# A change to a kernel

A Trainium2 kernel in raw Bass. Each change is traced through the code before it is run; then its result is given, and at the end why.

## The inputs

From the reference program:

~~~python
D_MODEL = 1024
BATCH = 1
SEQ = 512
DEPTH = 2
ROPE_THETA = 500000.0
NORM_EPS = 1e-6
Q_BLOCK = 128
NEG_INF = -1e30
MLA_HEADS = 8
MLA_Q_RANK = 256
MLA_KV_RANK = 128
MLA_NOPE_DIM = 64
MLA_ROPE_DIM = 32
MLA_V_DIM = 64
MLA_QK_DIM = MLA_NOPE_DIM + MLA_ROPE_DIM
NSA_HEADS = 8
NSA_KV_HEADS = 2
NSA_GROUP = NSA_HEADS // NSA_KV_HEADS
NSA_HEAD_DIM = 64
NSA_ROT_DIM = NSA_HEAD_DIM // 4
NSA_BRANCHES = 3
CMP_LEN = 32
CMP_STRIDE = 16
CMP_HIDDEN = 128
SLC_LEN = 64
SLC_TOPK = 16
WINDOW = 512
FORCE_SCORE = 1e6
D_MIX = MLA_HEADS * MLA_V_DIM + NSA_HEADS * NSA_HEAD_DIM
D_FF = 2816
CONV_WIDTH = 3
IN_SPLITS = (MLA_Q_RANK, MLA_KV_RANK, MLA_ROPE_DIM, NSA_HEADS * NSA_HEAD_DIM,
             NSA_BRANCHES * 2 * NSA_KV_HEADS * NSA_HEAD_DIM, NSA_HEADS * NSA_BRANCHES)
IN_COLS = sum(IN_SPLITS)
SPLIT_POINTS = tuple(int(v) for v in np.cumsum(IN_SPLITS)[:-1])
kernel_name = 'hybrid_mla_nsa_convffn'
_drawn_inputs = setup_inputs
def setup_inputs(seed: int = 0) -> dict:
    key = jax.random.key(seed)
    ks = jax.random.split(key, 20)
    def nrm(k, shape, scale):
        return jax.random.normal(k, shape, jnp.float32) * scale
    return {
        'x': nrm(ks[0], (BATCH, SEQ, D_MODEL), 1.0),
        'attn_norm': 1.0 + nrm(ks[1], (DEPTH, D_MODEL), 0.02),
        'w_in': nrm(ks[2], (DEPTH, D_MODEL, IN_COLS), D_MODEL ** -0.5),
        'mla_q_norm': 1.0 + nrm(ks[3], (DEPTH, MLA_Q_RANK), 0.02),
        'mla_kv_norm': 1.0 + nrm(ks[4], (DEPTH, MLA_KV_RANK), 0.02),
        'mla_w_uq': nrm(ks[5], (DEPTH, MLA_Q_RANK, MLA_HEADS * MLA_QK_DIM), MLA_Q_RANK ** -0.5),
        'mla_w_ukv': nrm(ks[6], (DEPTH, MLA_KV_RANK, MLA_HEADS * (MLA_NOPE_DIM + MLA_V_DIM)), MLA_KV_RANK ** -0.5),
        'nsa_gate_bias': nrm(ks[7], (DEPTH, NSA_HEADS * NSA_BRANCHES), 0.02),
        'nsa_cmp_pos': nrm(ks[8], (DEPTH, 2, CMP_LEN, NSA_HEAD_DIM), 0.1),
        'nsa_cmp_w1': nrm(ks[9], (DEPTH, 2, CMP_LEN * NSA_HEAD_DIM, CMP_HIDDEN), (CMP_LEN * NSA_HEAD_DIM) ** -0.5),
        'nsa_cmp_b1': nrm(ks[10], (DEPTH, 2, CMP_HIDDEN), 0.02),
        'nsa_cmp_w2': nrm(ks[11], (DEPTH, 2, CMP_HIDDEN, NSA_HEAD_DIM), CMP_HIDDEN ** -0.5),
        'w_out': nrm(ks[12], (DEPTH, D_MIX, D_MODEL), D_MIX ** -0.5),
        'ffn_norm': 1.0 + nrm(ks[13], (DEPTH, D_MODEL), 0.02),
        'ffn_w_up': nrm(ks[14], (DEPTH, D_MODEL, 2 * D_FF), D_MODEL ** -0.5),
        'ffn_conv_w': nrm(ks[15], (DEPTH, CONV_WIDTH, 2 * D_FF), CONV_WIDTH ** -0.5),
        'ffn_conv_b': nrm(ks[16], (DEPTH, 2 * D_FF), 0.02),
        'ffn_w_down': nrm(ks[17], (DEPTH, D_FF, D_MODEL), D_FF ** -0.5),
        'final_norm': 1.0 + nrm(ks[18], (D_MODEL,), 0.02),
    }
def setup_inputs(seed=0):
    import zlib
    import numpy as np
    out = dict(_drawn_inputs(seed))
    spreads = {}
    factors = {'attn_norm': 6.397,
     'mla_q_norm': 8.0,
     'mla_kv_norm': 8.0,
     'nsa_gate_bias': 8.0,
     'nsa_cmp_b1': 8.0,
     'ffn_conv_b': 2.718,
     'final_norm': 8.37,
     'ffn_norm': 3.126}
    for name, (base, spread) in spreads.items():
        noise = np.random.default_rng([zlib.crc32(name.encode()), seed]).standard_normal(out[name].shape)
        drawn = base * np.exp(spread * noise) if base else spread * noise
        out[name] = __import__('jax').numpy.asarray(drawn.astype(out[name].dtype))
    for name, factor in factors.items():
        out[name] = (out[name] * factor).astype(out[name].dtype)
    return out
~~~

## The kernel

This version passes the check below. Parts that the changes do not touch are left out, as marked.

~~~python
from contextlib import ExitStack
import numpy as np
import concourse.bass as bass
from concourse import mybir
F32 = mybir.dt.float32
F32R = mybir.dt.float32r
BF16 = mybir.dt.bfloat16
ALU = mybir.AluOpType
ACT = mybir.ActivationFunctionType
AX = mybir.AxisListType.X
P = 128
D = 1024
S = 512
L = 2
T = S // P
KD = D // P
# ... lines 17 to 19 left out
H = 8
QR, KVR, ROPE, NOPE, VD = 256, 128, 32, 64, 64
QK = NOPE + ROPE
HD = 64
ROT = HD // 4
G = 2
BR = 3
GROUP = H // G
CLEN, CSTRIDE, CHID = 32, 16, 128
NC = (S - CLEN) // CSTRIDE + 1
NCP = NC + 1
# ... lines 31 to 35 left out
COL_GATE = COL_KV + BR * 2 * G * HD
# ... lines 37 to 40 left out
MT = CLEN * HD // P
LAT = 3
KP_LAST = (1, 2, 3, 0)
CMP_COLS = 2 * NCP
# ... lines 45 to 55 stand in the diff
C_END = C_B1 + 2
SLOTS = 4
POS_WIN = 2
POS_UKV = POS_WIN + CH * KD // 2
POS_UQ = POS_UKV + 1
POS_CMP = POS_UQ + 2
POS_WOUT = -(-(POS_CMP + 4) // SLOTS) * SLOTS
POS_UP = POS_WOUT + KD
# ... lines 64 to 67 left out
assert POS_WOUT % SLOTS == 0 and POS_UP % SLOTS == 0 and POS_DOWN % SLOTS == 0
RAW_POS = [p for p in range(POS_WIN, POS_END) if not POS_CMP + 4 <= p < POS_WOUT]
# ... lines 70 to 72 left out
CMP_POS = list(range(POS_CMP, POS_CMP + 4))
LOADS_PER_SLOT = [sum(p % SLOTS == s for p in RAW_POS) for s in range(SLOTS)]
ITEMS = [("c", 0), ("c", 1), ("k", 0), ("q", 0), ("q", 1), ("q", 2), ("q", 3), ("k", 1)]
NI = len(ITEMS)
QK_STEPS = U_MLA - T
# ... lines 78 to 83 stand in the diff
    "hi_done": len(SPLIT_POS), "lo_done": len(SPLIT_POS), "split_used": len(USED_POS), "cmp_used": 4,
    "win_acc": CH * (T - 1), "pj_act": CH * T // 2, "pj_dve": CH * T // 2,
    "lat_sq": 1, "lat_ready": 1, "kpe_ready": 1, "lat_tp": 4, "cols_tp": 1, "lat_hi": 4,
    "lat_lo": 3, "kpe_lo": 1, "cols_ready": 1,
    "q_roped": 1, "k_roped": 1, "gate_in": 1, "gate_exp": 1, "gates_ready": 1,
    "v_acc": T, "v_ready": T, "qk_acc": 3 * H // 2, "qf_done": H, "qh_done": H, "kh_done": H // 2, "q_ready": H,
    "kl_done": H // 2,
    "sc_done": U, "max_done": U, "exp_done": U, "p_done": U, "t_done": U, "pt_done": U, "pv_done": U // 2,
# ... lines 92 to 100 left out
def at(s, l, n):
    return l * PER_LAYER[s.name] + (n + CREDIT.get(s.name, 0))
# ... lines 103 to 149 left out
def hybrid_layers(nc, a, out):
    with ExitStack() as ctx:
# ... lines 152 to 160 left out
        ht_hi = sb("ht_hi", [P, KD, S], F32R)
        ht_lo = sb("ht_lo", [P, KD, S], F32R)
# ... lines 163 to 168 left out
        ident_b = sb("ident_b", [P, P], BF16)
        causal = sb("causal", [P, P])
        causal_b = sb("causal_b", [P, P], BF16)
# ... lines 172 to 191 left out
        gate_e = sb("gate_e", [P, T, H * BR])
        gates = sb("gates", [P, T, H * BR])
        hid = sb("hid", [P, 2, G, NCP])
        hid_b = sb("hid_b", [P, 2])
        v_cmp = sb("v_cmp", [P, G, HD])
# ... lines 197 to 202 left out
        qs = sb("qs", [P, 8, S], F32R, attn)
        ks = sb("ks", [P, 8, S], F32R, attn)
        vm = sb("vm", [P, T, H * VD], F32, attn)
# ... lines 206 to 218 left out
        kc_hi, kc_lo = [b[:, :, P - NCP:P] for b in (kcz_hi, kcz_lo)]
# ... lines 220 to 222 left out
        scp = vm[:, 0:2, :].rearrange("p a (t h c) -> p (a t) h c", t=T // 2, h=H)
# ... lines 224 to 230 left out
        ps = ctx.enter_context(nc.psum_tensor("ps", [P, 8, S], F32))
# ... lines 232 to 240 left out
        lo_done = sem("lo_done")
# ... lines 242 to 257 left out
        gate_in = sem("gate_in")
        gate_exp = sem("gate_exp")
# ... lines 260 to 266 left out
        q_ready = sem("q_ready")
        kl_done = sem("kl_done")
        sc_done = sem("sc_done")
        max_done = sem("max_done")
        exp_done = sem("exp_done")
        p_done = sem("p_done")
        t_done = sem("t_done")
        pt_done = sem("pt_done")
# ... lines 275 to 279 left out
        k_twice = sem("k_twice")
        it_dve = sem("it_dve")
# ... lines 282 to 290 left out
        kch_done = sem("kch_done")
        kvc_ready = sem("kvc_ready")
        cs_acc = sem("cs_acc")
        cs_out = sem("cs_out")
        cs_back = sem("cs_back")
        cs_in = sem("cs_in")
        cs_max = sem("cs_max")
        cs_sub = sem("cs_sub")
        cs_exp = sem("cs_exp")
# ... lines 300 to 302 left out
        pct_ready = sem("pct_ready")
# ... lines 304 to 320 left out
        act_chain = ctx.enter_context(nc.semaphore("act_chain"))
# ... lines 322 to 388 left out
        def split(l, pos, turn=0):
            return at(lo_done, l, nth(SPLIT_POS, pos) + turn)
        def used(l, pos, turn=0):
# ... lines 392 to 406 left out
        def split_hi(act, l, pos, turn=0, turns=0):
# ... lines 408 to 411 left out
            else:
                act.wait_ge(split_used, at(split_used, l, back * len(USED_POS) + nth(USED_POS, prev) + turn))
# ... lines 414 to 416 left out
        def split_lo(dve, l, pos, turn=0):
            dve.wait_ge(hi_done, at(hi_done, l, nth(SPLIT_POS, pos) + turn))
# ... lines 419 to 421 left out
            last.then_inc(lo_done, 1)
# ... lines 423 to 425 left out
        def unit(u):
            i, n = ORDER[u % T], u // T
            if u < U_MLA:
                return i, n, 0
            n -= U_MLA // T
            return i, H // 2 + n // 2, n % 2
        def pt_half(u):
            return pts[(u // 2) % 2]
        def half_blocks(u):
            return max(unit(u)[0], unit(u - 1)[0]) + 1
        def pair_done(pair):
# ... lines 437 to 446 stand in the diff
            tt = nc.gpsimd.tensor_tensor
            def rotate(t, v, heads):
                c = rope[:, t, 0:ROT].unsqueeze(1).broadcast_to([P, heads, ROT])
                s = rope[:, t, ROT:2 * ROT].rearrange("p (a b) -> p a b", a=2).unsqueeze(1)\
                    .broadcast_to([P, heads, 2, ROT // 2])
                m0, m1 = tmp_pool[:, 0, 0:heads, :], tmp_pool[:, 1, 0:heads, :]
                tt(m0, v, c, ALU.mult)
                swapped = v.rearrange("p h (a b) -> p h a b", a=2)[:, :, ::-1, :]
                tt(m1.rearrange("p h (a b) -> p h a b", a=2), swapped, s, ALU.mult).then_inc(pool_chain, 1)
                pool.wait_ge(pool_chain, ch.next())
                return tt(v, m0, m1, ALU.add)
            with pool.Fori(0, L) as l:
# ... lines 459 to 461 left out
                pool.dma_start(norm_g[:, :], a["attn_norm"][bass.ds(l, 1), :].broadcast_to([P, D])).then_inc(g_loaded, 16)
# ... lines 463 to 481 left out
                tt(gate_e[:, :, :], proj[:, :, COL_GATE:COLS],
                   gate_b[:, :].unsqueeze(1).broadcast_to([P, T, H * BR]), ALU.add).then_inc(gate_in, 1)
# ... lines 484 to 501 left out
                tt(gelu_t, hid_flat, hid_flat, ALU.mult).then_inc(pool_chain, 1)
# ... lines 503 to 506 left out
                tt(gelu_t, gelu_t, hid_flat, ALU.mult).then_inc(pool_chain, 1)
# ... lines 508 to 515 left out
                def twice(g):
                    pool.wait_ge(it_dve, at(it_dve, l, ITEMS.index(("k", g)) + 1))
# ... lines 518 to 522 left out
                    last.then_inc(k_twice, 1)
                twice(0)
                pool.wait_ge(k_twice, at(k_twice, l, 1))
                pool.wait_ge(cs_max, at(cs_max, l, 1))
                tt(sc3, sc3, wide(0), ALU.subtract).then_inc(cs_sub, 1)
                pool.wait_ge(cs_factor, at(cs_factor, l, 1))
                tt(sc3, sc3, wide(1), ALU.mult).then_inc(pc_done, 1)
# ... lines 530 to 539 left out
        def _(act):
# ... lines 541 to 544 left out
            activate = nc.scalar.activation
            def norm_stats(l, w, t):
                act.wait_ge(x_done, at(x_done, l, w * T + t + 1))
                activate(ps[:, 2 * t:2 * t + 2, :], x[:, t, :].rearrange("p (a n) -> p a n", a=2), ACT.Square,
                                 scale=D ** -0.5, accum_out=ms[:, t:t + 1]).then_inc(act_chain, 1)
                act.wait_ge(act_chain, ch.next())
                activate(sd[:, t:t + 1], ms[:, t:t + 1], ACT.Sqrt, bias=eps[:, :]).then_inc(sd_done, 1)
# ... lines 552 to 558 left out
            with act.Fori(0, L) as l:
# ... lines 560 to 591 left out
                activate(lat_sd[:, :], lat_ms[:, :], ACT.Sqrt, bias=eps[:, :]).then_inc(lat_sq, 1)
# ... lines 593 to 598 left out
                for n in range(3):
                    act.wait_ge(lat_tp, at(lat_tp, l, n + 1))
                    activate(ht_hi[:, LAT + n, :], ps[:, n, :], ACT.Copy).then_inc(lat_hi, 1)
# ... lines 602 to 607 left out
                def q_hi(n):
                    act.wait_ge(qf_done, at(qf_done, l, n + 1))
                    activate(qs[:, 2 * (n % 4), :], qf[:, :], ACT.Copy).then_inc(qh_done, 1)
                def k_hi(pair, bank):
                    act.wait_ge(qk_acc, at(qk_acc, l, 3 * pair + 2))
                    for e in range(2):
                        last = activate(ks[0:NOPE, 4 * (pair % 2) + 2 * e, :], ps[e * NOPE:(e + 1) * NOPE, bank, :], ACT.Copy)
                    last.then_inc(kh_done, 1)
                q_hi(0)
# ... lines 617 to 623 stand in the diff
                    n = (unit(u)[0] + 1) * P
                    act.wait_ge(max_done, at(max_done, l, u + 1))
                    if u >= 3:
                        act.wait_ge(t_done, at(t_done, l, u - 2))
                    sc = score_banks(u)
                    for s in range(2):
                        last = activate(probs[:, u % 3, s, 0:n], sc[:, s, :], ACT.Exp,
                                        bias=nmax[:, u % 4, s:s + 1], accum_out=rsum[:, u % 4, s:s + 1])
                    last.then_inc(exp_done, 1)
                def evac_pt(u):
                    n = (unit(u)[0] + 1) * P
                    act.wait_ge(t_done, at(t_done, l, u + 1))
# ... lines 636 to 642 stand in the diff
                    activate(ht_hi[:, pair, :], ps[:, bank, :], ACT.Copy).then_inc(oh_done, 1)
                def item_hi(n):
                    kind, i = ITEMS[n]
                    act.wait_ge(it_tp, at(it_tp, l, n + 1))
                    for e in range(2):
                        own = halves(e)[0]
                        if kind == "k":
                            ins = activate(ks[own, 2 * (2 * i + e), :], ps[own, 7, :], ACT.Copy)
                        elif kind == "q":
                            ins = activate(qs[own, 2 * i + e, :], ps[own, 7, :], ACT.Copy, scale=HD ** -0.5)
                        else:
                            tok = ps[own, 7, :].rearrange("p (c m two) -> p two m c", two=2, m=MT // 2)
                            for part in range(2):
                                ins = activate(kst[i][0:HD, part * MT // 2:(part + 1) * MT // 2, e * NC:(e + 1) * NC],
# ... lines 657 to 681 stand in the diff
                        kv = HID_STEP.index(s)
                        act.wait_ge(cmp_used, at(cmp_used, l, 2 * kv + 2))
                        activate(hid_rows[:, kv, :], ps[0:CMP_COLS, 7, 0:CHID], ACT.Copy).then_inc(hid_out, 1)
                    if s == HIDT_STEP + 1:
                        act.wait_ge(gelu_in, at(gelu_in, l, 1))
                        activate(gelu_t, gelu_t, ACT.Exp, scale=-2.0 * (2.0 / np.pi) ** 0.5).then_inc(gelu_exp, 1)
                    if s == KVC_STEP:
                        act.wait_ge(kvc_acc, at(kvc_acc, l, 1))
                        act.wait_ge(kcz_ready, at(kcz_ready, l, 1))
                        activate(kc_hi[:, :, :], ps[:, 7, S - G * NCP:S].rearrange("p (g c) -> p g c", g=G), ACT.Copy)\
                            .then_inc(kch_done, 1)
                    if s in CS_STEP:
# ... lines 694 to 706 stand in the diff
                    split_hi(act, l, POS_WOUT + k)
                norm_stats(l, 1, 0)
                norm_stats(l, 1, 1)
# ... lines 710 to 719 left out
                def up_tail(f, fl, pos_turn):
# ... lines 721 to 727 left out
                    activate(silu[:, fl, :], conv[:, fl, 0, :], ACT.Silu).then_inc(silu_done, 1)
# ... lines 729 to 734 left out
                def g_split_hi(k, n, turn=0):
                    act.wait_ge(g_done, at(g_done, l, min(n + 1, FT) + turn))
                    if n >= 2:
                        act.wait_ge(split_used, used(l, POS_DOWN + n - 2, turn))
# ... lines 739 to 758 left out
            for t in range(T):
                act.wait_ge(x_done, at(x_done, L, t + 1))
                ins = activate(ps[:, 2 * t:2 * t + 2, :], x[:, t, :].rearrange("p (a n) -> p a n", a=2), ACT.Square,
                               scale=D ** -0.5, accum_out=ms[:, t:t + 1])
                ins.then_inc(act_chain, 1)
                act.wait_ge(act_chain, L * ch.per_layer + t + 1)
                activate(sd[:, t:t + 1], ms[:, t:t + 1], ACT.Sqrt, bias=eps[:, :]).then_inc(sd_done, 1)
        @block.vector
        def _(dve):
            ch = Steps(0)
            v = nc.vector
            tt, stt = v.tensor_tensor, v.scalar_tensor_tensor
            ch.per_layer = 2 * T + 3 + U_MLA + 2 * U_NSA + 6 + FT
            dve.sem_inc(lo_done, CREDIT["lo_done"])
# ... lines 773 to 777 left out
            v.tensor_copy(ident_b[:, :], ident[:, :]).then_inc(const_ready, 1)
# ... lines 779 to 806 left out
            with dve.Fori(0, L) as l:
# ... lines 808 to 880 left out
                def q_rows(n, bank):
                    dve.wait_ge(qk_acc, at(qk_acc, l, 3 * (n // 2) + (1, 3)[n % 2]))
                    if n >= 1:
                        dve.wait_ge(q_ready, at(q_ready, l, n))
                    tt(qf[:, :], ps[:, bank, :], table[:, :], ALU.mult).then_inc(qf_done, 1)
                def q_lo(n):
                    dve.wait_ge(qh_done, at(qh_done, l, n + 1))
                    i = 2 * (n % 4)
                    tt(qs[:, i + 1, :], qf[:, :], qs[:, i, :].bitcast(F32), ALU.subtract).then_inc(q_ready, 1)
                def k_lo(pair, bank):
                    dve.wait_ge(kh_done, at(kh_done, l, pair + 1))
                    for e in range(2):
                        c = 4 * (pair % 2) + 2 * e
                        last = tt(ks[0:NOPE, c + 1, :], ps[e * NOPE:(e + 1) * NOPE, bank, :], ks[0:NOPE, c, :].bitcast(F32),
                                  ALU.subtract)
                    last.then_inc(kl_done, 1)
# ... lines 897 to 901 left out
                def row_max(u):
                    n = (unit(u)[0] + 1) * P
                    dve.wait_ge(sc_done, at(sc_done, l, u + 1))
                    v.tensor_reduce(nmax[:, u % 4, :], score_banks(u), AX, ALU.max, negate=True)\
                        .then_inc(max_done, 1)
                def scale_probs(u):
                    n = (unit(u)[0] + 1) * P
                    dve.wait_ge(exp_done, at(exp_done, l, u + 1))
                    v.reciprocal(rinv[:, u % 4, :], rsum[:, u % 4, :]).then_inc(dve_chain, 1)
                    dve.wait_ge(dve_chain, ch.next())
                    r = rinv
                    if u >= U_MLA:
                        i, pair, branch = unit(u)
                        c = BR * 2 * (pair - H // 2) + 1 + branch
                        tt(rgate[:, u % 4, :], rinv[:, u % 4, :], gates[:, i, c:c + BR + 1:BR],
                           ALU.mult).then_inc(dve_chain, 1)
                        dve.wait_ge(dve_chain, ch.next())
                        r = rgate
                    for s in range(2):
                        last = v.tensor_scalar(probs[:, u % 3, s, 0:n], probs[:, u % 3, s, 0:n],
                                               r[:, u % 4, s:s + 1], None, ALU.mult)
                    last.then_inc(p_done, 1)
                def out_lo(pair, bank):
                    dve.wait_ge(oh_done, at(oh_done, l, pair + 1))
                    tt(ht_lo[:, pair, :], ps[:, bank, :], ht_hi[:, pair, :].bitcast(F32), ALU.subtract)\
                        .then_inc(ol_done, 1)
                def item_lo(n):
                    kind, i = ITEMS[n]
                    dve.wait_ge(it_act, at(it_act, l, n + 1))
                    for e in range(2):
                        own, other = halves(e)
                        if kind == "k":
                            c = 2 * (2 * i + e)
                            ins = tt(ks[own, c + 1, :], ps[own, 7, :], ks[own, c, :].bitcast(F32), ALU.subtract)
                        elif kind == "q":
                            ins = stt(out=qs[other, 2 * i + e, :], in0=ps[own, 7, :], scalar=HD ** -0.5,
                                      in1=qs[own, 2 * i + e, :].bitcast(F32), op0=ALU.mult, op1=ALU.subtract)
                        else:
                            tok = ps[own, 7, :].rearrange("p (c m two) -> p two m c", two=2, m=MT // 2)
                            for part in range(2):
                                ins = v.tensor_copy(kst[i][HD:P, part * MT // 2:(part + 1) * MT // 2,
                                                           e * NC:(e + 1) * NC], tok[:, 1, :, part:part + NC])
                    ins.then_inc(it_dve, 1)
                def cs_mask(b):
                    t2 = slice(b * T // 2, (b + 1) * T // 2)
                    dve.wait_ge(cs_back, at(cs_back, l, b + 1))
                    tt(scp[:, t2, :, :], ps[:, 7, :].rearrange("p (t h c) -> p t h c", t=T // 2, h=H),
                       cmask[:, t2, :].unsqueeze(2).broadcast_to([P, T // 2, H, NCP]), ALU.add).then_inc(cs_in, 1)
# ... lines 950 to 952 left out
                def cs_scale():
                    dve.wait_ge(cs_exp, at(cs_exp, l, 1))
# ... lines 955 to 957 left out
                    dve.wait_ge(dve_chain, ch.next())
                    tt(cstat[:, 0, :, :], cstat[:, 2, :, :], gates[:, :, 0:H * BR:BR], ALU.mult).then_inc(dve_chain, 1)
                    dve.wait_ge(dve_chain, ch.next())
# ... lines 961 to 971 stand in the diff
                        dve.wait_ge(dve_chain, ch.next())
                        for kv in range(2):
                            c = kv * CMP_COLS
                            last = v.tensor_scalar(hid[:, kv, :, 0:NC],
# ... lines 976 to 1004 stand in the diff
                        cs_scale()
                    if s == 3:
                        dve.wait_ge(gate_exp, at(gate_exp, l, 1))
# ... lines 1008 to 1018 stand in the diff
                    split_lo(dve, l, POS_WOUT + k)
                add_x(l, 1, 0)
                norm_rows(l, 1, 0)
# ... lines 1022 to 1035 left out
                def up_tail(f, fl, turn):
                    for tap in (1, 0):
                        for uv in range(2):
                            if tap == 1:
                                dve.wait_ge(t0_done, at(t0_done, l, turn + 2 * fl + uv + 1))
# ... lines 1041 to 1048 left out
                    dve.wait_ge(silu_done, at(silu_done, l, turn // 2 + fl + 1))
                    dve.wait_ge(conv_done, at(conv_done, l, turn // 2 + fl + 1))
# ... lines 1051 to 1059 left out
                def g_split_lo(k, n, turn=0):
                    dve.wait_ge(gh_done, at(gh_done, l, n + 1 + turn))
                    tt(g_lo[:, n % 2, :].unsqueeze(1), g_all[:, bass.ds(k, 1), :],
                       g_hi[:, n % 2, :].unsqueeze(1).bitcast(F32), ALU.subtract).then_inc(gl_done, 1)
# ... lines 1064 to 1086 left out
        def _(pe):
            mm = nc.tensor.matmul
# ... lines 1089 to 1102 left out
            with pe.Fori(0, L) as l:
# ... lines 1104 to 1124 left out
                def win_piece(c, n):
                    pos = POS_WIN + c * KD // 2 + n
                    kp = KP_LAST[n] if c == CH - 1 else n
                    pe.wait_ge(lo_done, split(l, pos))
                    w = [wslot(b, pos, [2, CW]) for b in (w_hi, w_lo)]
                    for kk in range(2):
                        k = 2 * kp + kk
                        first, final = n + kk == 0, n == KD // 2 - 1 and kk == 1
# ... lines 1133 to 1184 left out
                def keys(pair, bank):
                    c = slice(2 * pair * NOPE, 2 * (pair + 1) * NOPE)
                    mm3(ps[:, bank, :], [w[:, c] for w in ukv], lat(0, every), True, True).then_inc(qk_acc, 1)
                pe.wait_ge(lo_done, split(l, POS_UQ + 1))
                pe.wait_ge(lat_lo, at(lat_lo, l, 3))
                pe.wait_ge(kpe_lo, at(kpe_lo, l, 1))
                queries(0, 0)
# ... lines 1192 to 1198 stand in the diff
                def scores(u):
# ... lines 1200 to 1207 stand in the diff
                            c = 4 * (pair % 2) + 2 * s
                            mm3(sc[:, s, :], [qs[:, c, qt], qs[:, c + 1, qt]], [ks[:, c, 0:n], ks[:, c + 1, 0:n]],
                                True, False)
# ... lines 1211 to 1233 stand in the diff
                    _, pair, branch = unit(u)
                    n, q0 = half_blocks(u), (half_blocks(u) - 2) * P
                    pe.wait_ge(pt_done, at(pt_done, l, u + 1))
                    r = pair - H // 2
                    bank = 6 if r < 0 else 6 + r % 2
                    first = u % T == 1 and branch == 0
                    if first and pair > 0:
                        if r >= 2:
                            pe.wait_ge(ol_done, at(ol_done, l, pair - 1))
                        elif r == 1:
                            pe.wait_ge(pct_ready, at(pct_ready, l, G))
                        else:
                            pe.wait_ge(ol_done, at(ol_done, l, pair))
                    closing = r >= 0 and branch == 1 and u % T == T - 1
                    def compressed(hh, stop):
                        m, g = NCP * (hh % GROUP), hh // GROUP
                        return mm(ps[64 * (hh % 2):64 * (hh % 2) + HD, bank, :], v_cmp[m:m + NCP, g, :],
                                  pct[m:m + NCP, g, :], start=False, stop=stop)
                    if closing:
                        if r == 0:
                            pe.wait_ge(pct_ready, at(pct_ready, l, G))
                            settle(pe)
                        compressed(2 * r, False)
                    for b in range(n):
                        q = P if b == n - 1 else 0
                        for s in range(2):
                            if r < 0:
                                v = vm[:, b, (2 * pair + s) * VD:(2 * pair + s + 1) * VD]
                            else:
                                c = COL_KV + (branch + 1) * 2 * G * HD + G * HD + r // 2 * HD
                                v = proj[:, b, c:c + HD]
                            last = mm(ps[64 * s:64 * s + VD, bank, q0 + q:q0 + 2 * P], v, pt_half(u)[:, s, b, q:2 * P],
                                      start=b == 0 and (first or r < 0),
                                      stop=b == n - 1 and (r < 0 or (closing and s == 0)))
                    if closing:
                        last = compressed(2 * r + 1, True)
                    last.then_inc(pv_done, 1)
                def item(n):
                    kind, i = ITEMS[n]
                    if n >= 1:
                        pe.wait_ge(it_act, at(it_act, l, n))
                        pe.wait_ge(it_dve, at(it_dve, l, n))
# ... lines 1276 to 1296 left out
                def project_out(t, slot_w, lhs, start, stop):
                    tk = slice(t * P, (t + 1) * P)
                    for hf in range(2):
                        last = mm3(ps[:, 2 * t + hf, :], [lhs[0][:, tk], lhs[1][:, tk]],
                                   [b[:, slot_w, hf * HALF:(hf + 1) * HALF] for b in (w_hi, w_lo)], start, stop)
                    return last
                def scores_back(b):
                    for t in range(2 * b, 2 * b + 2):
                        for g in range(G):
                            c = (t % 2) * G * P + g * P
# ... lines 1307 to 1330 stand in the diff
                            pe.wait_ge(v_ready, at(v_ready, l, 1))
                        elif s % T == 0:
                            pe.wait_ge(qf_done, at(qf_done, l, 2 * pair))
                        elif s % T == 1:
                            pe.wait_ge(qf_done, at(qf_done, l, 2 * pair + 1))
                        else:
                            pe.wait_ge(kl_done, at(kl_done, l, pair + 1))
                        if s - 1 in ITEM_STEP:
                            pe.wait_ge(it_dve, at(it_dve, l, ITEM_STEP.index(s - 1) + 1))
                        if s - 1 in HID_STEP:
# ... lines 1341 to 1357 stand in the diff
                            pe.wait_ge(qf_done, at(qf_done, l, min(s // 2 + 3, H)))
                    if s == ITEM_STEP[0]:
                        pe.wait_ge(q_roped, at(q_roped, l, 1))
                        pe.wait_ge(k_roped, at(k_roped, l, 1))
                    if s in ITEM_STEP:
                        n = ITEM_STEP.index(s)
                        if n == 2:
                            pe.wait_ge(kvc_ready, at(kvc_ready, l, 1))
                        if n == NI - 1:
                            pe.wait_ge(cs_in, at(cs_in, l, 2))
                        if s - 1 in CS_STEP:
                            pe.wait_ge(cs_out, at(cs_out, l, CS_STEP.index(s - 1) + 1))
                        item(n)
                    if s in HID_STEP:
                        if s == HID_STEP[0]:
                            pe.wait_ge(it_act, at(it_act, l, 2))
                            pe.wait_ge(it_dve, at(it_dve, l, 2))
# ... lines 1375 to 1397 left out
                    if s in CS_STEP:
                        g = CS_STEP.index(s)
                        n = sum(t < s for t in ITEM_STEP)
                        pe.wait_ge(it_dve, at(it_dve, l, n))
                        pe.wait_ge(kvc_ready, at(kvc_ready, l, 1))
# ... lines 1403 to 1408 left out
                    if s in BACK_STEP:
                        b = BACK_STEP.index(s)
                        if b == 0:
                            pe.wait_ge(cs_out, at(cs_out, l, G))
# ... lines 1413 to 1415 left out
                    if s in PC_STEP:
                        g = PC_STEP.index(s)
                        if g == 0:
                            pe.wait_ge(it_dve, at(it_dve, l, NI))
                            pe.wait_ge(pc_done, at(pc_done, l, 1))
                        else:
                            pe.wait_ge(pct_ready, at(pct_ready, l, g))
                        for t in range(T):
# ... lines 1424 to 1429 stand in the diff
                        if k == 0 and t == T - 1:
                            pe.wait_ge(ol_done, at(ol_done, l, H))
                        last = project_out(t, k % SLOTS, [ht_hi[:, k, :], ht_lo[:, k, :]], k == 0, False)
                    last.then_inc(split_used, 1)
                for t in range(T):
                    for k in range(KD - SLOTS, KD):
                        if t == 0:
                            pe.wait_ge(lo_done, split(l, POS_WOUT + k))
# ... lines 1438 to 1451 left out
                pe.wait_ge(lo_done, split(l, POS_UP))
# ... lines 1453 to 1455 left out
                pe.wait_ge(lo_done, split(l, POS_UP + 1))
# ... lines 1457 to 1459 left out
                up_half(POS_UP, 0, 0, slice(two, S)).then_inc(split_used, 1)
                up_half(POS_UP + 1, 1, 0, slice(three, S)).then_inc(split_used, 1)
                for uv in range(2):
                    pe.wait_ge(lo_done, split(l, POS_UP + 2 + uv))
                    up_half(POS_UP + 2 + uv, 4 + uv, 0).then_inc(split_used, 1)
                with pe.Fori(0, FT // 2 - 1) as j:
                    for e in range(2):
                        pe.wait_ge(g_done, at(g_done, l, e + 1 + 2 * j))
                        for uv in range(2):
                            pos = POS_UP + SLOTS + 2 * e + uv
                            pe.wait_ge(lo_done, split(l, pos, SLOTS * j))
                            up_half(pos, 4 * e + uv, SLOTS * j).then_inc(split_used, 1)
                g_pair = [[g_hi[:, slot, :], g_lo[:, slot, :]] for slot in range(2)]
                def down_ready(n, turn=0):
                    pe.wait_ge(lo_done, split(l, POS_DOWN + n, turn))
                    pe.wait_ge(gl_done, at(gl_done, l, n + 1 + turn))
# ... lines 1476 to 1521 left out
~~~

## The check

Each version is built for the chip and then run in the instruction-level simulator with its race detector on. The run must end, and the outputs must be finite and agree with the reference within bounds. A version can fail by a data race, a semaphore race, a deadlock, NaN or inf, wrong values, a read of memory that it has not written, or a refusal by the build. The simulator fills memory that was never written with NaN and refuses most reads of bytes that still belong to an earlier tile.

## Change 1, to the kernel above

~~~diff
--- before.py
+++ after.py
@@ -45,11 +45,9 @@
 U_MLA = (H // 2) * T
 U_NSA = (H // 2) * 2 * T
 U = U_MLA + U_NSA
-LAG = 4
+LAG = 5
+T_LAG = 3
 ORDER = (2, 3, 0, 1)
-PT_FIRST_MLA = (0, 2)
-VALUES_FIRST = (4, 6)
-PT_FIRST_NSA = (0, 1, 2)
 C_TAP, C_CB = 0, TAPS * 2 * FT
 C_POS = C_CB + 2 * FT
 C_B1 = C_POS + 2 * MT
@@ -78,6 +76,7 @@
 ITEM_STEP = [3, 5, 12, 13, 14, 16, 17, 23]
 HID_STEP, HIDT_STEP, KVC_STEP = [6, 7], 8, 11
 CS_STEP, BACK_STEP, CS_MAX_STEP, CS_SCALE_STEP, PC_STEP = [15, 18], [19, 20], 21, 23, [25, 26]
+V_ORDER = (3, 1, 0, 2)
 PER_LAYER = {
     "x_done": 2 * T, "sd_done": 2 * T, "hn_done": 2 * T, "tp_done": 4 * T, "hh_done": 4 * T,
     "hl_done": 4 * T,
@@ -437,10 +436,11 @@
             n = pair + 1 if pair < H // 2 else H // 2 + 2 * (pair - H // 2 + 1)
             return n * T // 2
         def score_banks(u):
-            n = (unit(u)[0] + 1) * P
-            if u >= U_MLA and 2 * n <= S:
-                return ps[:, 2 * (u % 2), 0:2 * n].rearrange("p (a n) -> p a n", a=2)
-            return ps[:, 2 * (u % 2):2 * (u % 2) + 2, 0:n]
+            i = unit(u)[0]
+            n = (i + 1) * P
+            if i < 2:
+                return ps[:, 5 - i, 0:2 * n].rearrange("p (a n) -> p a n", a=2)
+            return ps[:, 6 - 2 * i:8 - 2 * i, 0:n]
         @block.gpsimd
         def _(pool):
             ch = Steps(2 * (T + T * BR) + 3)
@@ -617,7 +617,7 @@
                 k_hi(0, 1)
                 q_hi(1)
                 for n in range(T):
-                    t = T - 1 - n
+                    t = V_ORDER[n]
                     act.wait_ge(v_acc, at(v_acc, l, n + 1))
                     activate(vm[:, t, :], ps[:, 4 + t, :], ACT.Copy).then_inc(v_ready, 1)
                 def exps(u):
@@ -636,7 +636,7 @@
                     if u >= 4:
                         act.wait_ge(pv_done, at(pv_done, l, u // 2 - 1))
                     b, q = n // P, (n // P - 1) % 2 * P
-                    activate(pt_half(u)[:, :, 0:b, q:q + P], ps[:, 4:6, 0:n].rearrange("p a (b q) -> p a b q", q=P),
+                    activate(pt_half(u)[:, :, 0:b, q:q + P], score_banks(u).rearrange("p a (b q) -> p a b q", q=P),
                              ACT.Copy).then_inc(pt_done, 1)
                 def evac_out(pair, bank):
                     act.wait_ge(pv_done, at(pv_done, l, pair_done(pair)))
@@ -657,25 +657,17 @@
                                                tok[:, 0, :, part:part + NC], ACT.Copy)
                     ins.then_inc(it_act, 1)
                 for s in range(U + LAG):
-                    early = s % T in (PT_FIRST_MLA if s < U_MLA else PT_FIRST_NSA)
-                    if early and 0 <= s - 2 < U:
-                        evac_pt(s - 2)
-                    if s < QK_STEPS and s % T == 1:
-                        k_hi(s // T + 1, 7)
-                    if s < U:
-                        exps(s)
-                    if s < QK_STEPS and s % 2 == 0:
-                        q_hi(s // 2 + 2)
-                    if s == 2:
-                        act.wait_ge(gate_in, at(gate_in, l, 1))
-                        activate(gates[:, :, :], gate_e[:, :, :], ACT.Exp, scale=-1.0).then_inc(gate_exp, 1)
+                    if 0 <= s - T_LAG < U:
+                        evac_pt(s - T_LAG)
                     if LAG <= s < U_MLA + LAG and (s - LAG) % T == T - 1:
                         evac_out((s - LAG) // T, 6)
                     if s - LAG >= U_MLA and (s - LAG - U_MLA) % (2 * T) == 2 * T - 1:
                         pair = (s - LAG - U_MLA) // (2 * T)
                         evac_out(H // 2 + pair, 6 + pair % 2)
-                    if not early and 0 <= s - 2 < U:
-                        evac_pt(s - 2)
+                    if s < QK_STEPS and s % T == 1:
+                        k_hi(s // T + 1, 7)
+                    if s < QK_STEPS and s % 2 == 0:
+                        q_hi(s // 2 + 2)
                     if s in ITEM_STEP:
                         item_hi(ITEM_STEP.index(s))
                     if s in HID_STEP:
@@ -694,13 +686,18 @@
                         g = CS_STEP.index(s)
                         act.wait_ge(cs_acc, at(cs_acc, l, g + 1))
                         activate(cs_t[g], ps[:, 7, :], ACT.Copy).then_inc(cs_out, 1)
-                    if s == CS_MAX_STEP + 1:
-                        act.wait_ge(cs_sub, at(cs_sub, l, 1))
-                        activate(scp, scp, ACT.Exp).then_inc(cs_exp, 1)
                     if s in PC_STEP:
                         g = PC_STEP.index(s)
                         act.wait_ge(pc_tp, at(pc_tp, l, g + 1))
                         activate(pct[:, g, :], ps[:, 7, :], ACT.Copy).then_inc(pct_ready, 1)
+                    if s < U:
+                        exps(s)
+                    if s == 2:
+                        act.wait_ge(gate_in, at(gate_in, l, 1))
+                        activate(gates[:, :, :], gate_e[:, :, :], ACT.Exp, scale=-1.0).then_inc(gate_exp, 1)
+                    if s == CS_MAX_STEP + 1:
+                        act.wait_ge(cs_sub, at(cs_sub, l, 1))
+                        activate(scp, scp, ACT.Exp).then_inc(cs_exp, 1)
                     if s == U_MLA + 4 * T:
                         split_hi(act, l, POS_WOUT)
                 for k in range(1, KD):
@@ -961,11 +958,13 @@
                     tt(cstat[:, 1, :, :], cstat[:, 0, :, :],
                        rowok[:, :].unsqueeze(2).broadcast_to([P, T, H]), ALU.mult).then_inc(cs_factor, 1)
                 for s in range(U + LAG):
-                    if s < U:
-                        row_max(s)
-                    if s - 1 in ITEM_STEP:
-                        item_lo(ITEM_STEP.index(s - 1))
-                    if s == HIDT_STEP + 1:
+                    if s < QK_STEPS and s % 2 == 0:
+                        q_rows(s // 2 + 2, 7)
+                    if s < QK_STEPS and s % T == 1:
+                        k_lo(s // T + 1, 7)
+                    if s in ITEM_STEP:
+                        item_lo(ITEM_STEP.index(s))
+                    if s == HIDT_STEP:
                         dve.wait_ge(hid_tp, at(hid_tp, l, 1))
                         pos = ps[:, 7, 0:2 * CMP_COLS].rearrange("p (a c) -> p a c", a=2)[:, :, 2 * NC]
                         tt(hid_b[:, :], pos, cols[:, C_B1:C_B1 + 2], ALU.add).then_inc(dve_chain, 1)
@@ -976,29 +975,32 @@
                                                    ps[:, 7, c:c + G * NC].rearrange("p (g c) -> p g c", g=G),
                                                    hid_b[:, kv:kv + 1], None, ALU.add)
                         last.then_inc(hid_in, 1)
-                    if s == HIDT_STEP + 2:
+                    if s == KVC_STEP:
+                        dve.wait_ge(kch_done, at(kch_done, l, 1))
+                        tt(kc_lo[:, :, :], ps[:, 7, S - G * NCP:S].rearrange("p (g c) -> p g c", g=G),
+                           kc_hi[:, :, :].bitcast(F32), ALU.subtract)
+                        v.tensor_copy(v_cmp[:, :, :], ps[:, 7, 0:G * HD].rearrange("p (g c) -> p g c", g=G))\
+                            .then_inc(kvc_ready, 1)
+                    if s in BACK_STEP:
+                        cs_mask(BACK_STEP.index(s))
+                    if s < U:
+                        row_max(s)
+                    if s < QK_STEPS and s % 2 == 0:
+                        q_lo(s // 2 + 2)
+                    if 0 <= s - 1 < U:
+                        scale_probs(s - 1)
+                    if LAG <= s < U_MLA + LAG and (s - LAG) % T == T - 1:
+                        out_lo((s - LAG) // T, 6)
+                    if s - LAG >= U_MLA and (s - LAG - U_MLA) % (2 * T) == 2 * T - 1:
+                        pair = (s - LAG - U_MLA) // (2 * T)
+                        out_lo(H // 2 + pair, 6 + pair % 2)
+                    if s == HIDT_STEP + 1:
                         dve.wait_ge(gelu_exp, at(gelu_exp, l, 1))
                         v.tensor_scalar(gelu_t, gelu_t, 1.0, None, ALU.add).then_inc(dve_chain, 1)
                         dve.wait_ge(dve_chain, ch.next())
                         v.reciprocal(gelu_t, gelu_t).then_inc(dve_chain, 1)
                         dve.wait_ge(dve_chain, ch.next())
                         tt(hid_flat, hid_flat, gelu_t, ALU.mult).then_inc(hid_ready, 1)
-                    if s == KVC_STEP + 1:
-                        dve.wait_ge(kch_done, at(kch_done, l, 1))
-                        tt(kc_lo[:, :, :], ps[:, 7, S - G * NCP:S].rearrange("p (g c) -> p g c", g=G),
-                           kc_hi[:, :, :].bitcast(F32), ALU.subtract)
-                        v.tensor_copy(v_cmp[:, :, :], ps[:, 7, 0:G * HD].rearrange("p (g c) -> p g c", g=G))\
-                            .then_inc(kvc_ready, 1)
-                    if s - 1 in BACK_STEP:
-                        cs_mask(BACK_STEP.index(s - 1))
-                    if s < QK_STEPS and s % 2 == 0:
-                        q_rows(s // 2 + 2, 7)
-                    if 0 <= s - 1 < U:
-                        scale_probs(s - 1)
-                    if s < QK_STEPS and s % T == 1:
-                        k_lo(s // T + 1, 7)
-                    if s < QK_STEPS and s % 2 == 1:
-                        q_lo(s // 2 + 2)
                     if s == CS_MAX_STEP:
                         cs_less_max()
                     if s == CS_SCALE_STEP:
@@ -1008,11 +1010,6 @@
                         v.tensor_scalar(gates[:, :, :], gates[:, :, :], 1.0, None, ALU.add).then_inc(dve_chain, 1)
                         dve.wait_ge(dve_chain, ch.next())
                         v.reciprocal(gates[:, :, :], gates[:, :, :]).then_inc(gates_ready, 1)
-                    if LAG <= s < U_MLA + LAG and (s - LAG) % T == T - 1:
-                        out_lo((s - LAG) // T, 6)
-                    if s - LAG >= U_MLA and (s - LAG - U_MLA) % (2 * T) == 2 * T - 1:
-                        pair = (s - LAG - U_MLA) // (2 * T)
-                        out_lo(H // 2 + pair, 6 + pair % 2)
                     if s == U_MLA + 4 * T + 1:
                         split_lo(dve, l, POS_WOUT)
                 for k in range(1, KD):
@@ -1192,7 +1189,7 @@
                 keys(0, 1)
                 queries(1, 2)
                 for n in range(T):
-                    t = T - 1 - n
+                    t = V_ORDER[n]
                     pe.wait_ge(pj[t % 2], at(pj[t % 2], l, 3 * T // 2 + t // 2 + 1))
                     mm3(ps[:, 4 + t, :], lat(0, slice(t * P, (t + 1) * P)), [w[:, H * NOPE:] for w in ukv], True,
                         True).then_inc(v_acc, 1)
@@ -1200,8 +1197,8 @@
                     i, pair, branch = unit(u)
                     n = (i + 1) * P
                     qt = slice(i * P, (i + 1) * P)
-                    if u >= 2:
-                        pe.wait_ge(exp_done, at(exp_done, l, u - 1))
+                    if u >= T:
+                        pe.wait_ge(pt_done, at(pt_done, l, u - T + 1))
                     sc = score_banks(u)
                     for s in range(2):
                         if u < U_MLA:
@@ -1211,23 +1208,17 @@
                         else:
                             h = 2 * (pair - H // 2) + s
                             c = 4 * (h // GROUP) + 2 * branch
-                            first = s == 0 or 2 * n > S
-                            mm(sc[:, s, :], qs[:, h, qt], ks[:, c, 0:n], start=first, stop=False)
+                            mm(sc[:, s, :], qs[:, h, qt], ks[:, c, 0:n], start=True, stop=False)
                             mm(sc[:, s, :], qs[:, h, qt], ks[:, c + 1, 0:n], start=False, stop=False)
-                        if u < U_MLA or 2 * n > S:
-                            last = mm(sc[:, s, n - P:n], ident_b[:, :], causal_b[:, :], start=False, stop=True)
-                    if u >= U_MLA and 2 * n <= S:
-                        last = mm(sc[:, :, n - P:n], ident_b[:, :],
-                                  causal_b[:, :].unsqueeze(1).broadcast_to([P, 2, P]), start=False, stop=True)
+                        last = mm(sc[:, s, n - P:n], ident_b[:, :], causal_b[:, :], start=False, stop=True)
                     last.then_inc(sc_done, 1)
                 def turn(u):
                     i = unit(u)[0]
                     pe.wait_ge(p_done, at(p_done, l, u + 1))
-                    if u >= 1:
-                        pe.wait_ge(pt_done, at(pt_done, l, u))
+                    sc = score_banks(u)
                     for s in range(2):
                         for b in range(i + 1):
-                            last = nc.tensor.transpose(ps[:, 4 + s, b * P:(b + 1) * P],
+                            last = nc.tensor.transpose(sc[:, s, b * P:(b + 1) * P],
                                                        probs[:, u % 3, s, b * P:(b + 1) * P], ident[:, :])
                     last.then_inc(t_done, 1)
                 def values(u):
@@ -1307,24 +1298,8 @@
                             last = nc.tensor.transpose(ps[:, 7, c:c + P], cs_t[g][:, t * P:(t + 1) * P], ident[:, :])
                     last.then_inc(cs_back, 1)
                 for s in range(U + LAG):
-                    if s < U_MLA and s % T == 0:
-                        pe.wait_ge(q_ready, at(q_ready, l, 2 * (s // T) + 2))
-                        pe.wait_ge(kl_done, at(kl_done, l, s // T + 1))
-                    if s == U_MLA:
-                        pe.wait_ge(it_dve, at(it_dve, l, 5))
-                        pe.wait_ge(k_twice, at(k_twice, l, 1))
-                    if s == U_MLA + GROUP * T:
-                        pe.wait_ge(k_twice, at(k_twice, l, 2))
-                    if s < U:
-                        scores(s)
-                    if s == 1:
+                    if s == 2:
                         pe.wait_ge(v_ready, at(v_ready, l, T))
-                    if s in (U + 1, U + 2):
-                        pe.wait_ge(exp_done, at(exp_done, l, U))
-                        pe.wait_ge(lo_done, split(l, POS_WOUT))
-                        project_out(s - U - 1, 0, [ht_hi[:, 0, :], ht_lo[:, 0, :]], True, False)
-                    if s >= LAG and s in VALUES_FIRST and s % 2 == 1:
-                        values(s - LAG)
                     if s < QK_STEPS and s % T < 3:
                         pair = s // T + 1
                         if s == 0:
@@ -1341,17 +1316,15 @@
                             pe.wait_ge(hid_out, at(hid_out, l, HID_STEP.index(s - 1) + 1))
                         if s - 1 == HIDT_STEP:
                             pe.wait_ge(hid_in, at(hid_in, l, 1))
-                        if s - 1 == KVC_STEP:
-                            pe.wait_ge(kvc_ready, at(kvc_ready, l, 1))
                         if s % T == 1:
                             keys(pair, 7)
                         else:
                             queries(2 * pair + (s % T) // 2, 7)
-                    if s >= LAG and s not in VALUES_FIRST and s % 2 == 1:
+                    if 0 <= s - T_LAG < U:
+                        turn(s - T_LAG)
+                    if s >= LAG and (s - LAG) % 2 == 1:
                         values(s - LAG)
-                    if 0 <= s - 2 < U:
-                        turn(s - 2)
-                    if T <= s <= QK_STEPS:
+                    if T - 1 <= s <= QK_STEPS:
                         if s < QK_STEPS and s % T == 1:
                             pe.wait_ge(kl_done, at(kl_done, l, s // T + 2))
                         else:
@@ -1424,6 +1397,22 @@
                             last = nc.tensor.transpose(ps[:, 7, t * P:(t + 1) * P],
                                                        scp[:, t, g * GROUP:(g + 1) * GROUP, :], ident[:, :])
                         last.then_inc(pc_tp, 1)
+                    if s < U_MLA and s % T == 0:
+                        pe.wait_ge(q_ready, at(q_ready, l, 2 * (s // T) + 2))
+                        pe.wait_ge(kl_done, at(kl_done, l, s // T + 1))
+                    if s == U_MLA:
+                        pe.wait_ge(it_dve, at(it_dve, l, 4))
+                        pe.wait_ge(k_twice, at(k_twice, l, 1))
+                    if s == U_MLA + 2 * T:
+                        pe.wait_ge(it_dve, at(it_dve, l, 5))
+                    if s == U_MLA + GROUP * T:
+                        pe.wait_ge(k_twice, at(k_twice, l, 2))
+                    if s < U:
+                        scores(s)
+                    if s in (U + 1, U + 2):
+                        pe.wait_ge(pt_done, at(pt_done, l, s - T_LAG))
+                        pe.wait_ge(lo_done, split(l, POS_WOUT))
+                        project_out(s - U - 1, 0, [ht_hi[:, 0, :], ht_lo[:, 0, :]], True, False)
                 for k in range(KD - SLOTS):
                     pe.wait_ge(lo_done, split(l, POS_WOUT + k))
                     for t in range(2 if k == 0 else 0, T):
~~~

### Trace

1. Hunks, in order.
 - `LAG` goes 4→5; `T_LAG = 3` is new; the `PT_FIRST_*` and `VALUES_FIRST` tuples go.
 - `V_ORDER = (3, 1, 0, 2)` is new.
 - `score_banks`: i=0 → bank 5, i=1 → bank 4, i=2 → banks 2,3, i=3 → banks 0,1.
 - ACT: V evacuation order; `evac_pt` reads `score_banks(u)`; the step body is reordered, `exps` last.
 - DVE: `item_lo`, hidden, KVC and `cs_mask` work moves one step earlier, ahead of `row_max`; `q_lo` moves to even steps.
 - PE: V order; `scores` waits on `pt_done`; the causal matmul is now per s; `turn` writes `score_banks`; loop reordered with `scores` last; the `it_dve` wait is split into 4 and 5; `project_out` waits on `pt_done`.

2. Are the units' banks disjoint? With `ORDER = (2, 3, 0, 1)`, u=0 takes banks 2,3; u=1 takes 0,1; u=2 takes bank 5, columns 0:256; u=3 takes bank 4, columns 0:512. Unit 4 returns to banks 2,3. `scores(4)` waits `pt_done` ≥ 4-4+1 = 1, which is `evac_pt(0)`, the last reader. At u=19 it waits 16, which is `evac_pt(15)`. The last unit, u=47, waits 44, `evac_pt(43)`. Reuse is ordered.

3. Two halves share one bank for i<2. Does the second `start=True` harm the first half? Per the Trainium skill's PSUM page, a first matmul clears written bits over the whole bank but not the data. For s=0 all matmuls, the causal one included, now finish inside the s loop before s=1 starts, so no open sum is cut. `ident_b` by `causal_b` is unchanged in kind and covers `n - P:n` of its own half. The transposes in `turn` overwrite, and `p_done` follows `exp_done`, so both score readers are finished by then.

4. First trips. Bank 2 held `queries(1, 2)` and bank 1 held `keys(0, 1)`. `scores(0)` comes after `q_ready` ≥ 2 and `kl_done` ≥ 1, so their DVE readers are done. V blocks land in banks 7,5,4,6; `v_ready` 1 still frees bank 7 at s=0, because `V_ORDER[0]` is 3. Banks 5 and 4 are first scored at s=2 and s=3, after the printed `if s == 2: pe.wait_ge(v_ready, at(v_ready, l, T))`. What earlier used bank 3 is in lines left out; `kpe_lo`, `lat_lo` and `v_ready` 1 precede it on PE.

5. Can the new order deadlock? At step 5: PE issues `keys(2,7)`, `turn(2)`, then waits `kl_done` 3. ACT runs `evac_pt(2)` (needs `turn(2)`, issued), then `k_hi(2,7)`. DVE runs `k_lo` before `row_max(5)`. No cycle. At step 8: PE waits `qf_done` 6 (`q_rows(5)`, DVE step 6), then `turn(5)` needs `p_done` 6 (DVE step 6), then `values(3)` needs `pt_done` 4 (ACT step 7). `evac_out(0, 6)` at ACT step 8 needs `pv_done` 2, which `values(3)` supplies. `evac_pt(6)` at ACT step 9 needs `pv_done` 2 as well. At step 3 the widened `T - 1 <= s` waits `qf_done` 4, from `q_rows(3)` at DVE step 2. These close.

6. Probs slots: `exps(u)` waits `t_done` ≥ u-2, i.e. `turn(u-3)`, issued in PE step u before `scores(u)`. That holds for u=3 through u=47.

7. NSA operands. `scores(16)` needs items c0, c1, k0 and q0, which is `it_dve` 4. `scores(24)` is the first with heads 2,3 and gets `it_dve` 5. `scores(32)` needs k1 and q2; `k_twice` 2 follows `it_dve` 8. Items overwrite `qs` and `ks` only after PE has passed the MLA scores that read them: q2 writes `qs` 4,5 at step 16, after `scores(15)`. No fault here.

8. `cs_mask` moved from DVE step `s - 1 in BACK_STEP` to `s in BACK_STEP`, and `LAG` grew. Which bytes does it write? `scp = vm[:, 0:2, :].rearrange("p a (t h c) -> p (a t) h c", t=T // 2, h=H)` is an alias of V. NC = (512-32)//16+1 = 31 and NCP = 32, so t·h·c = 2·8·32 = 512, and `scp[:, 0:2]` is the whole of `vm[:, 0, :]`. Thus `cs_mask(0)` overwrites all V of token block 0, and `cs_mask(1)` all of block 1. Are the MLA readers of `vm` finished?

9. The last MLA reader is `values(15)`. `unit(15)` has i=1 and pair 3, and `half_blocks(15)` = max(1, 0)+1 = 2, so it reads `vm[:, 0, 384:512]` and `vm[:, 1, 384:512]`. When does PE issue it? `if s >= LAG and (s - LAG) % 2 == 1` with LAG 5 gives s=20. Before the change LAG 4 and `s % 2 == 1` gave s=19, ahead of the back transposes of step 19.

10. When does `cs_mask(0)` run? `BACK_STEP` is [19, 20], so DVE step 19. Its one wait is `dve.wait_ge(cs_back, at(cs_back, l, b + 1))`, value 1, and `cs_back` is incremented by `scores_back(0)` in PE step 19. So after PE step 19's transposes DVE may write `vm[:, 0, :]`, while `values(15)` is still to be issued in PE step 20. Nothing on DVE waits for `pv_done` 8 before the write.

11. Does PE instead wait for DVE, making the order fixed? Between `scores_back(0)` and `values(15)` the PE waits are: `scores(19)`, `pt_done` 16 (ACT step 18); `turn(17)`, `p_done` 18, from `scale_probs(17)` at DVE step 18, before `cs_mask(0)`; and `values(15)`, `pt_done` 16. PE step 19 is no `ITEM_STEP`, `CS_STEP` or `PC_STEP`. None of these follows `cs_mask(0)`. Lines 1413 to 1415 are left out, but they belong to the `BACK_STEP` block: in step 19 they stand before or around the transposes, and in step 20 after `values(15)`; a wait there cannot order this pair unless it waited inside step 19 for the mask itself, which would only fix the wrong order.

12. So a PE read of `vm[:, 0, 384:512]` and a DVE write of the same bytes are unordered in each layer. If the write wins, compressed scores take the place of V for heads 6 and 7, giving wrong sums too. For `cs_mask(1)` the write follows `scores_back(1)` in PE step 20, behind `values(15)`, so block 1 is safe.

13. Remaining places. `project_out` at s=49 writes banks 0,1 after `pt_done` 46 (unit 45, banks 0,1); at s=50 it writes banks 2,3 after `pt_done` 47 (unit 46, which also covers unit 44, banks 2,3). Bank 6 is reused at s=10 after `ol_done` 1, `out_lo` at DVE step 8. The DVE chain waits each stand directly behind their increments, so moving them keeps the counts.

14. Weighing: deadlock and build refusals found no support; bank reuse is guarded. The one fault is the V buffer overwritten by `cs_mask(0)` while `values(15)` has yet to read it, with no semaphore between them in either direction. It exists on every schedule as a missing order, so the race detector should meet it first; wrong values rank second. The forecast is a data race.

Verdict before the run: it fails with a data race (chance of passing: 4 in 100).

### Result

The version failed with a data race.

~~~text
RaceCondition: Single-core race (core 0)
READ(vm) without proper synchronization with prior op WRITE(vm) which is DVE instruction #208, but this READ is only synchronized with DVE instructions through #207.
Prior Instruction I-2804 : DVE TensorTensor wait:S[cs_back]>=R[DVE_tmp_2216] out=[dt.float32@vm_set:[[2048, 128], [1, 512]]] in=[dt.float32@ps_set+3584:[[4096, 128], [1, 512]], dt.float32@cmask_set:[[128, 128], [32, 2], [0, 8], [1, 32]]] op=AluOpType.add  update:S[cs_in]++1
Current Instruction I-5012 :  PE Matmult wait:S[pt_done]>=R[PE_tmp_4944] out=[dt.float32@ps_set+3072:[[4096, 64], [1, 256]]] in=[dt.float32@probs_t1_set:[[2048, 128], [1, 256]], dt.float32@vm_set+384:[[2048, 128], [1, 64]]] start_tensor_calc=True stop_tensor_calc=False tile_size=(128, 64) tile_position=(0, 0) 
~~~

## Trying a fix

Steps 8 to 12 found this: DVE #208 is `cs_mask(0)`, writing `vm` columns 0:512 after `cs_back`. PE I-5012 is `values(15)` reading `vm_set+384` into bank 6. The mask needs `pv_done` `U_MLA // 2`; waiting there keeps `LAG` and the step order. No other printed place shows the slip.

~~~diff
--- before.py
+++ after.py
@@ -943,4 +943,5 @@
                     t2 = slice(b * T // 2, (b + 1) * T // 2)
                     dve.wait_ge(cs_back, at(cs_back, l, b + 1))
+                    dve.wait_ge(pv_done, at(pv_done, l, U_MLA // 2))
                     tt(scp[:, t2, :, :], ps[:, 7, :].rearrange("p (t h c) -> p t h c", t=T // 2, h=H),
                        cmask[:, t2, :].unsqueeze(2).broadcast_to([P, T // 2, H, NCP]), ALU.add).then_inc(cs_in, 1)
~~~

Count 8 of `pv_done` comes from `values(15)`, the last MLA reader of `vm`, so the write follows it. The new risk is a deadlock at DVE step 19. PE reaches `values(15)` needing `pt_done` 16 and `p_done` 18, both supplied by step 18, so none should arise. Later `pv_done` increments are ordered on PE. A race over an unprinted alias remains possible, but the printed bank, slot and operand guards support a pass. Chance of passing: 87 in 100.

The patched version passed the check.

The pass confirms the missing wait: `pv_done` 8 before the mask cures the fault and leaves the change otherwise whole. It gives up an overlap: DVE's work from step 19's mask on now holds until `values(15)` in PE step 20. At b = 1 the wait is redundant, since `cs_back` 2 already follows. Issuing `values(15)` ahead of `scores_back(0)` would also give this order. The patched version was not run on a chip, and no run tested another hunk alone.

## Why change 1 failed

Bytes reused under another name need an order from the last reader to the first overwriting write; a semaphore raised before that read is issued gives none. In the passing kernel `LAG = 4` put the read in PE step 19, ahead of the transposes that raise `cs_back`.

A run on the chip can go wrong the same way: the Trainium skill's overview page calls unsynced concurrent access to the same memory a real hazard.

The trace in hindsight. The forecast was right, by the real cause. Steps 8 to 11 decided it. Step 5 is false in "`values(3)` needs `pt_done` 4 (ACT step 7)": `evac_pt(s - T_LAG)` runs unit 3 at step 6, so the value comes one step earlier; the no-cycle conclusion stands. Step 11 reasoned about left-out lines 1413 to 1415 by their place; the message settles that they give no order. Step 4 left bank 3's earlier use open. Step 1 is too broad in putting the hidden work ahead of `row_max`: the block now at `HIDT_STEP + 1` moves one step earlier but stays behind it, which changes nothing here. It is also wrong that `exps` and `scores` stand last: on ACT the `gates` and `scp` exponentials and `split_hi` follow `exps`, and on PE `project_out` follows `scores`. Step 7 is false in that `scores(16)` needs c0 and c1: its printed operands are the `qs` and `ks` that q0 and k0 fill, and `it_dve` 4 is needed because q0 is the fourth item. The patched version passing settles the other bank, probs and wait checks for the simulator.

To carry over. When a pipeline lag or the order of steps changes, find the last read of each buffer whose bytes are overwritten, under the same name or another, and check that what the overwriting engine waits for comes after that read.
